# A change to a kernel

A Trainium2 kernel in raw Bass. Each change is traced through the code before it is run; then its result is given, and at the end why.

## The inputs

From the reference program:

~~~python
D_MODEL = 2048
BATCH = 1
SEQ = 1024
DEPTH = 1
CHUNK = 64
LEFT_CHUNKS = 8
N_BAND = LEFT_CHUNKS + 1
HEAD_DIM = 128
D_MIX = D_MODEL
D_A = D_MIX // 2
D_B = D_MIX - D_A
H_A = D_A // HEAD_DIM
H_B = D_B // HEAD_DIM
REL_CLIP = 128
H_IDX = 8
D_IDX = 64
TOPK_MAX = 256
Q_BLOCK = 128
D_PLE = 256
ROPE_THETA = 10000.0
LN_EPS = 1e-5
NEG = -1e30
ALPHA = (2.0 * DEPTH) ** 0.25
BETA = (8.0 * DEPTH) ** -0.25
SPLIT_SIZES = (D_A, D_A, D_A, D_A, D_B, HEAD_DIM, HEAD_DIM, D_B, H_IDX * D_IDX, D_IDX, H_IDX)
V_PARTS = (2, 6)
D_IN = sum(SPLIT_SIZES)
SPLIT_IDX = tuple(int(v) for v in np.cumsum(SPLIT_SIZES)[:-1])
kernel_name = 'hybrid_chunk_relpos_dsa_deepnorm'
_drawn_inputs = setup_inputs
def setup_inputs(seed: int = 0) -> dict:
    key = jax.random.key(seed)
    ks = jax.random.split(key, 14)
    f32 = jnp.float32
    x = jax.random.normal(ks[0], (BATCH, SEQ, D_MODEL), f32)
    p = jax.random.normal(ks[1], (DEPTH, BATCH, SEQ, D_PLE), f32)
    start = jax.random.randint(ks[2], (BATCH, 1), 0, 4096, dtype=jnp.int32)
    positions = start + jnp.arange(SEQ, dtype=jnp.int32)[None, :]
    col_scale = jnp.concatenate([jnp.full((n,), BETA if i in V_PARTS else 1.0, f32)
                                 for i, n in enumerate(SPLIT_SIZES)])
    w_in = jax.random.normal(ks[3], (DEPTH, D_MODEL, D_IN), f32) * (D_MODEL ** -0.5) * col_scale
    b_in = 0.01 * jax.random.normal(ks[4], (DEPTH, D_IN), f32)
    rel_bias = 0.2 * jax.random.normal(ks[5], (DEPTH, H_A, 2 * REL_CLIP + 1), f32)
    w_out = jax.random.normal(ks[6], (DEPTH, D_MIX, D_MODEL), f32) * (D_MIX ** -0.5) * BETA
    w_ple = jax.random.normal(ks[7], (DEPTH, D_PLE, D_MODEL), f32) * (D_PLE ** -0.5) * BETA
    w_ple_gate = jax.random.normal(ks[8], (DEPTH, D_MODEL, D_MODEL), f32) * (D_MODEL ** -0.5)
    b_ple_gate = 0.01 * jax.random.normal(ks[9], (DEPTH, D_MODEL), f32)
    ln_g = 1.0 + 0.02 * jax.random.normal(ks[10], (DEPTH, D_MODEL), f32)
    ln_b = 0.01 * jax.random.normal(ks[11], (DEPTH, D_MODEL), f32)
    return {'x': x, 'p': p, 'positions': positions, 'w_in': w_in, 'b_in': b_in, 'rel_bias': rel_bias,
            'w_out': w_out, 'w_ple': w_ple, 'w_ple_gate': w_ple_gate, 'b_ple_gate': b_ple_gate,
            'ln_g': ln_g, 'ln_b': ln_b}
def setup_inputs(seed=0):
    import zlib
    import numpy as np
    out = dict(_drawn_inputs(seed))
    spreads = {}
    factors = {'b_in': 8.0,
     'rel_bias': 8.0,
     'w_out': 3.039,
     'b_ple_gate': 54.87,
     'ln_g': 8.197,
     'ln_b': 16.649}
    for name, (base, spread) in spreads.items():
        noise = np.random.default_rng([zlib.crc32(name.encode()), seed]).standard_normal(out[name].shape)
        drawn = base * np.exp(spread * noise) if base else spread * noise
        out[name] = __import__('jax').numpy.asarray(drawn.astype(out[name].dtype))
    for name, factor in factors.items():
        out[name] = (out[name] * factor).astype(out[name].dtype)
    return out
~~~

## The kernel

This version passes the check below. Parts that the changes do not touch are left out, as marked.

~~~python
from contextlib import ExitStack
import numpy as np
import concourse.bass as bass
from concourse import mybir
F32 = mybir.dt.float32
F32R = mybir.dt.float32r
BF16 = mybir.dt.bfloat16
I32 = mybir.dt.int32
ALU = mybir.AluOpType
ACT = mybir.ActivationFunctionType
P = 128
SEQ = 1024
D_MODEL = 2048
# ... lines 14 to 17 left out
H_A = 8
# ... lines 19 to 29 left out
KT = D_MODEL // P
ST = SEQ // P
HALF = SEQ // 2
COL = 512
# ... lines 34 to 51 left out
class Store:
    def __init__(self, nc, ctx):
        self.nc, self.ctx = nc, ctx
    def sb(self, name, shape, dt=F32):
        return self.ctx.enter_context(self.nc.sbuf_tensor(name, shape, dt))
    def ps(self, name, shape):
        return self.ctx.enter_context(self.nc.psum_tensor(name, shape, F32))
class Chain:
    def __init__(self, eng, sem):
        self.eng, self.sem, self.n, self.base = eng, sem, 0, 0
# ... lines 62 to 71 left out
    def leave(self, count):
        assert self.n == self.per, self.n
# ... lines 74 to 80 left out
def rotary_argument(nc, step, ang, turns, arg, quarter, sign, before=None):
    step(nc.vector.tensor_scalar(turns, ang, 1.0 / (2 * np.pi), quarter, ALU.mult, ALU.add))
    step(nc.vector.tensor_scalar(turns, turns, ROUND, -ROUND, ALU.add, ALU.add))
    if before is not None:
        before()
    step(nc.vector.scalar_tensor_tensor(arg, turns, -TWO_PI_1, ang, ALU.mult, ALU.add))
    step(nc.vector.scalar_tensor_tensor(arg, turns, -TWO_PI_2, arg, ALU.mult, ALU.add))
    step(nc.vector.scalar_tensor_tensor(arg, turns, -TWO_PI_3, arg, ALU.mult, ALU.add))
    if quarter:
        step(nc.vector.tensor_scalar(arg, arg, 0.5 * np.pi, None, ALU.add))
# ... lines 91 to 93 left out
def load_index_phase(nc, block, sem, m, io):
    with ExitStack() as ctx:
        st = Store(nc, ctx)
        RAW, PART = 2, 4
        w_raw = st.sb("iw_raw", [P, RAW, 4, P])
        w_hi = st.sb("iw_hi", [P, PART, 4, P], F32R)
        w_lo = st.sb("iw_lo", [P, PART, 4, P], F32R)
        ki_hi = st.sb("ki_hi", [P, SEQ], F32R)
        ki_lo = st.sb("ki_lo", [P, SEQ], F32R)
        w_idx = st.sb("w_idx", [P, ST, H_IDX])
# ... lines 104 to 110 stand in the diff
        pos, ang, turns, rest = (m.scores[:, n * SEQ:(n + 1) * SEQ] for n in range(4))
        pos_i = rest.bitcast(I32)
        proj = [st.ps(f"i_proj{n}", [P, 2, COL]) for n in range(2)]
        dots = [st.ps(f"i_dots{n}", [P, 2, COL]) for n in range(2)]
        x_ps = [dots[g // 2][:, g % 2, :].rearrange("p (k q) -> p k q", k=4) for g in range(4)]
# ... lines 116 to 122 stand in the diff
        rel_in, rel_ok, rel_out = sem("rel_in"), sem("rel_ok"), sem("rel_out")
        raw_in = [sem("iw_in0"), sem("iw_in1")]
        hi_ok, lo_ok, chunk_used = sem("iw_hi_ok"), sem("iw_lo_ok"), sem("iw_used")
        plain_ok, rope_steps, roped, part_hi, part_lo = (
            sem("i_plain_ok"), sem("i_rope_steps"), sem("i_roped"), sem("i_part_hi"), sem("i_part_lo"))
        ki_both, wi_turned, wi_ok = sem("ki_both"), sem("wi_turned"), sem("wi_ok")
        dots_ok, relu_ok, score_ok, corner_ok = sem("dots_ok"), sem("relu_ok"), sem("score_ok"), sem("corner_ok")
        x_rows = io["x"].rearrange("(t p) d -> t p d", p=P)
        tables = [(m.sin_i, 0.0), (m.cos_i, 0.25)]
# ... lines 132 to 140 stand in the diff
        m.index_scored = score_ok, len(steps)
        def parts(t, h):
            at, low, high = slice(h * COL, (h + 1) * COL), slice(0, D_IDX), slice(D_IDX, P)
            if t == 0:
                return [(low, ki_hi[low, at], ki_lo[low, at])]
            return [(low, qi[0][low, at], qi[0][high, at]), (high, qi[1][high, at], qi[1][low, at])]
# ... lines 147 to 155 stand in the diff
                    sp.wait_ge(lo_ok, k - RAW + 1)
                sp.dma_start(w_raw[:, k % RAW, :, 0:n], w_rows[k % 4, :, :, c0:c0 + n]).then_inc(raw_in[k % RAW], 16)
            for s in range(ST):
                x_tile(s)
                if s in (2, 4):
                    w_chunk(s - 2)
# ... lines 162 to 168 stand in the diff
            sp.wait_ge(rel_ok, 1)
            sp.dma_start(io["rel_pad"][:, 0:3 * P - 1], rel[:, 0:3 * P - 1]).then_inc(rel_out, 16)
            sp.wait_ge(rel_out, 16)
            pad = io["rel_pad"]
            sp.dma_start(io["rel_skew"], bass.AP(tensor=pad.tensor, offset=pad.offset + P - 1,
                                                 ap=[[3 * P, H_A], [-1, P], [1, 2 * P]])).then_inc(rel_out, 16)
            sp.wait_ge(rel_out, 32)
        @block.gpsimd
        def _(pool):
            nc.gpsimd.memset(m.ident, 0.0).then_inc(ident_zero, 1)
            pool.wait_ge(ident_zero, 1)
            nc.gpsimd.affine_select(out=m.ident, in_=m.ident, compare_op=ALU.not_equal, fill=1.0, base=0,
                                    pattern=[[-1, P]], channel_multiplier=1).then_inc(ident_ok, 1)
            for k in range(4 * TILES):
                n = cols[k // 4][1]
                pool.wait_ge(hi_ok, k + 1)
                nc.gpsimd.tensor_tensor(w_lo[:, k % PART, :, 0:n], w_raw[:, k % RAW, :, 0:n],
                                        f(w_hi[:, k % PART, :, 0:n]), ALU.subtract).then_inc(lo_ok, 1)
        @block.tensor
# ... lines 188 to 197 stand in the diff
                return matmul3(nc, proj[t % 2][0:n, h, :], w_hi[:, c % PART, k % 4, 0:n], w_lo[:, c % PART, k % 4, 0:n],
                               m.x_hi[:, k, at], m.x_lo[:, k, at], k == 0, k == KT - 1)
            with pe.Fori(0, ST // 4) as i:
                for j in range(2):
                    for g in range(4):
                        turn_group(i * 2 + j, j, 16 * (i + 1), g)
            for n in range(4 * (ST // 2)):
                s, g = ST // 2 + n // 4, n % 4
                turn_group(s, s % 2, 16 * (s // 2 + 1), g)
                if n == 0:
                    pe.wait_ge(x_free, 4 * (ST // 2 + 1))
                if n % 4 == 0:
                    pe.wait_ge(lo_ok, n // 4 + 1)
                product(0, n, 0)
            pe.wait_ge(small_in, 64)
            nc.tensor.transpose(b_ps, b_row[:], m.ident[0:BIAS_COLS, 0:BIAS_COLS]).then_inc(b_turned, 1)
            def dot(n):
                t, hh, b = steps[n]
                if n == 0:
                    pe.wait_ge(ki_both, 32)
# ... lines 218 to 224 stand in the diff
                    pe.wait_ge(part_lo, 2 * t + 4)
# ... lines 226 to 232 stand in the diff
            pe.wait_ge(x_free, 4 * (ST + 1))
            for t in range(TILES):
                if t >= 2:
                    pe.wait_ge(plain_ok, 2 * t - 2)
                if t == 1:
                    pe.wait_ge(b_ok, 1)
                for k in range(KT):
                    c = 4 * t + k // 4
                    for n in range(PER_TILE):
                        if t >= 2 and STEP_AT[n] == k:
                            dot((t - 2) * PER_TILE + n)
# ... lines 244 to 250 left out
                if t == 1:
                    pe.wait_ge(plain_ok, 2)
                    for h in range(2):
                        for j in range(4):
                            last = nc.tensor.transpose(w_ps[:, h, bass.ts(j, H_IDX)], plain[D_IDX:KW, h, bass.ts(j, P)],
                                                       m.ident[D_IDX:KW, D_IDX:KW])
                        last.then_inc(wi_turned, 1)
            for n in range(3 * PER_TILE, 4 * PER_TILE):
                dot(n)
        @block.scalar
        def _(act):
# ... lines 262 to 267 left out
            def x_parts(first, end):
                with act.Fori(first, end) as i:
                    for j in range(2):
                        s = i * 2 + j
                        for g in range(4):
                            act.wait_ge(x_turned, 4 * s + g + 1)
                            nc.scalar.copy(m.x_hi[:, 4 * g:4 * g + 4, bass.ds(s * P, P)], x_ps[g]).then_inc(x_hi_ok, 1)
            def split_hi(k):
                n = cols[k // 4][1]
                act.wait_ge(raw_in[k % RAW], 16 * (k // RAW + 1))
                if k >= PART:
                    act.wait_ge(chunk_used, k - PART + 1)
                nc.scalar.copy(w_hi[:, k % PART, :, 0:n], w_raw[:, k % RAW, :, 0:n]).then_inc(hi_ok, 1)
            def table(n):
                act.wait_ge(rest_ok, n + 1)
                nc.scalar.activation(tables[n][0], rest, ACT.Sin).then_inc(tab_ok, 1)
# ... lines 284 to 290 stand in the diff
            split_hi(0)
            split_hi(1)
            x_parts(ST // 4, ST // 4 + 1)
            split_hi(2)
            split_hi(3)
            x_parts(ST // 4 + 1, ST // 2)
            for t in range(TILES):
# ... lines 298 to 304 stand in the diff
                            if STEP_AT[j] // 4 == c:
                                relu((t - 2) * PER_TILE + j)
                bias = m.kw_bias if t == 0 else m.b_col[:, COL_QI + t - 1:COL_QI + t]
                act.wait_ge(chunk_used, 4 * (t + 1))
                if t < TILES - 1:
                    split_hi(4 * t + 7)
                if t == 0:
                    table(0)
                    table(1)
                if t == 0:
                    act.wait_ge(small_in, 64)
                if t == 1:
                    act.wait_ge(b_ok, 1)
                for h in range(2):
                    if t == 1:
                        act.wait_ge(part_lo, h + 1)
                        act.wait_ge(wi_turned, h + 1)
                    elif t:
                        act.wait_ge(part_lo, 2 * t - 1 + h)
                    nc.scalar.activation(plain[0:n, h, :], proj[t % 2][0:n, h, :], ACT.Identity, bias=bias[0:n, :])
                    for q in range(n // 32):
                        o = q ^ 1
# ... lines 327 to 332 stand in the diff
                        act.wait_ge(dots_ok, (t - 1) * PER_TILE)
                    for rows, hi, _ in parts(t, h):
                        last = nc.scalar.copy(hi, plain[rows, h, :])
                    last.then_inc(part_hi, 1)
            for n in range(3 * PER_TILE, 4 * PER_TILE):
                relu(n)
        @block.vector
        def _(dve):
            dve.sem_inc(x_free, 4)
            with dve.Fori(0, ST // 2) as i:
                for j in range(2):
                    s = i * 2 + j
                    for g in range(4):
                        dve.wait_ge(x_hi_ok, 4 * s + g + 1)
                        part = (slice(None), slice(4 * g, 4 * g + 4), bass.ds(s * P, P))
                        nc.vector.tensor_tensor(m.x_lo[part], x_ps[g], f(m.x_hi[part]), ALU.subtract).then_inc(x_free, 1)
# ... lines 349 to 351 left out
            dve.wait_ge(small_in, 64)
            tc.link(nc.vector.tensor_copy(pos, pos_i))
            tc.link(nc.vector.tensor_scalar(ang, pos, m.rotary[:, 0:1], None, ALU.mult))
            for n, (_, quarter) in enumerate(tables):
                rotary_argument(nc, tc.link, ang, turns, rest, quarter, m.rotary[:, 2:3], (lambda: dve.wait_ge(tab_ok, 1)) if n else None) \
                    .then_inc(rest_ok, 1)
            dve.wait_ge(rel_in, 16)
            nc.vector.tensor_copy(rel[:, 0:P - 1], rel[:, P - 1:P].to_broadcast([H_A, P - 1])).then_inc(rel_ok, 1)
            ch = Chain(dve, rope_steps)
            def score(n):
# ... lines 362 to 368 stand in the diff
                    nc.vector.tensor_scalar(at, d, wi, None, ALU.mult).then_inc(score_ok, 1)
                    return
                dve.wait_ge(score_ok, n if hh else n - PER_TILE + 2)
                nc.vector.scalar_tensor_tensor(at, d, wi, at, ALU.mult, ALU.add).then_inc(score_ok, 1)
            for t in range(TILES):
                r = D_IDX if t == 0 else P
                for h in range(2):
                    at = slice(h * COL, (h + 1) * COL)
                    dve.wait_ge(plain_ok, 2 * t + h + 1)
                    if t == 0 and h == 0:
                        dve.wait_ge(tab_ok, 2)
                    ch.step(nc.vector.tensor_tensor(plain[0:r, h, :], plain[0:r, h, :], m.cos_i[0:r, at], ALU.mult))
                    ch.link(nc.vector.tensor_tensor(swapped[0:r, h, :], swapped[0:r, h, :], m.sin_i[0:r, at], ALU.mult))
                    nc.vector.tensor_tensor(plain[0:r, h, :], plain[0:r, h, :], swapped[0:r, h, :], ALU.add).then_inc(roped, 1)
                    dve.wait_ge(part_hi, 2 * t + h + 1)
                    for rows, hi, lo in parts(t, h):
                        last = nc.vector.tensor_tensor(lo, plain[rows, h, :], f(hi), ALU.subtract)
# ... lines 386 to 391 left out
                if t:
                    for n in range((t - 1) * PER_TILE, t * PER_TILE):
                        score(n)
            for b in range(FIRST_PICKED, ST):
                end = SCORE_AT[b] + (b + 1) * P
                dve.wait_ge(score_ok, 4 * PER_TILE)
                nc.vector.memset(m.scores[0:CHUNK, end - CHUNK:end], NEG).then_inc(corner_ok, 1)
            dve.wait_ge(corner_ok, ST - FIRST_PICKED)
def gate_phase(nc, block, sem, m, io):
    with ExitStack() as ctx:
        st = Store(nc, ctx)
# ... lines 403 to 413 left out
        NP, NG = D_PLE // P, KT
        CH = NP + NG
        BLOCKS = D_MODEL // COL
# ... lines 417 to 431 left out
        def _(sp):
# ... lines 433 to 436 left out
            with sp.Fori(0, BLOCKS) as i:
                for c in range(CH):
                    sp.wait_ge(lo_ok, i * CH + c + 1)
                    rows = io["w_ple"][c * P:(c + 1) * P] if c < NP else io["w_pg"][(c - NP) * P:(c - NP + 1) * P]
                    sp.dma_start(w_raw[:, c % SLOTS, :], rows[:, bass.ds(i * COL, COL)]).then_inc(raw_in[c % SLOTS], 16)
                    if c == SLOTS:
                        sp.wait_ge(bank_free, (i + 1) * ST)
                        sp.dma_start(bias[:], io["b_pg"][bass.ds(i * COL, COL)].partition_broadcast(P)).then_inc(bias_in, 16)
        @block.gpsimd
        def _(pool):
            pool.sem_inc(lo_ok, SLOTS)
            with pool.Fori(0, BLOCKS) as i:
                for c in range(CH):
                    pool.wait_ge(hi_ok, i * CH + c + 1)
                    nc.gpsimd.tensor_tensor(w_lo[:, c % SLOTS, :], w_raw[:, c % SLOTS, :], f(w_hi[:, c % SLOTS, :]),
                                            ALU.subtract).then_inc(lo_ok, 1)
        @block.tensor
        def _(pe):
# ... lines 455 to 461 stand in the diff
                    last = nc.tensor.transpose(bank[s][:, bass.ts(k, P)], p_row[:, s, bass.ts(k, P)], m.ident)
                last.then_inc(p_turned, 1)
            pe.wait_ge(p_lo_ok, ST)
            with pe.Fori(0, BLOCKS) as i:
                for c in range(CH):
                    pe.wait_ge(lo_ok, i * CH + c + 1 + SLOTS)
                    for s in range(ST):
                        at = bass.ts(s, P)
                        if c == 0:
                            pe.wait_ge(bank_free, i * ST + s + 1)
# ... lines 472 to 488 left out
        def _(act):
            def split_hi(i, c):
                c, i = c % CH, i + c // CH
                act.wait_ge(raw_in[c % SLOTS], 16 * (i * (CH // SLOTS) + c // SLOTS + 1))
                old = c - SLOTS
                if old % CH == NP - 1:
                    act.wait_ge(ple_done, (i + old // CH + 1) * ST)
                elif old % CH == CH - 1:
                    if not (isinstance(i, int) and i == 0):
                        act.wait_ge(gate_done, i * ST)
                elif old >= 0 or not (isinstance(i, int) and i == 0):
                    before = (i + old // CH) * len(counted) + counted.index(old % CH) + 1
                    act.wait_ge(chunk_used, before)
                nc.scalar.copy(w_hi[:, c % SLOTS, :], w_raw[:, c % SLOTS, :]).then_inc(hi_ok, 1)
            def column_block(i, last):
                for c in range(CH):
                    if c + 2 < CH or not last:
                        split_hi(i, c + 2)
# ... lines 507 to 512 left out
                for s in range(ST + 1):
# ... lines 514 to 516 left out
                    if s and s % 2 == 0:
                        act.wait_ge(bank_free, i * ST + ST + s)
                        act.dma_start(out_cols[:, s - 2:s, bass.ds(i * COL, COL)], term[:, s - 2:s, :]).then_inc(term_out[s // 2 - 1], 16)
            act.wait_ge(*m.index_scored)
            for s in range(ST):
                act.wait_ge(p_turned, s + 1)
                nc.scalar.copy(pt_hi[:, :, bass.ts(s, P)], bank[s][:, 0:NP * P].rearrange("p (k q) -> p k q", k=NP)) \
                    .then_inc(p_hi_ok, 1)
            split_hi(0, 0)
            split_hi(0, 1)
# ... lines 527 to 531 left out
        def _(dve):
            dve.sem_inc(bank_free, ST)
            for s in range(ST):
                dve.wait_ge(p_hi_ok, s + 1)
                part = (slice(None), slice(None), bass.ts(s, P))
# ... lines 537 to 550 left out
            def column_block(i, pick):
                pick()
                dve.wait_ge(bias_in, 16 * (i + 1))
                for s in range(ST + 1):
                    if s < ST:
                        dve.wait_ge(gate_done, i * ST + s + 1)
                        nc.vector.tensor_tensor(bank[s][:], bank[s][:], bias[:], ALU.add).then_inc(biased, 1)
# ... lines 558 to 600 left out
def heads_phase(nc, block, sem, m, io):
    with ExitStack() as ctx:
        st = Store(nc, ctx)
# ... lines 604 to 622 left out
        proj = m.proj
# ... lines 624 to 627 left out
        v_tiles = lambda v, r: v[:, bass.ts(r, COL)].rearrange("p (t d) -> p t d", d=P)
# ... lines 629 to 647 left out
        A_TURN, B_TURN = 4 * PER, 2 * PER
# ... lines 649 to 658 left out
        def turn_b(j, last=False):
            tiles = [] if last else [("q", COL_QB + 1 + j, True), ("g", COL_GB + 1 + j, False)]
            c0 = (H_A + 1) * A_TURN
            return Turn(tiles, H_A + j, "B", j * B_TURN + c0, j * (B_TURN // SLOTS) + c0 // SLOTS,
# ... lines 663 to 699 left out
        def _(sp):
            sp.wait_ge(*m.masks_done)
            def run(t, more):
                for c in range(PER * len(t.tiles)):
# ... lines 704 to 709 left out
                    sp.dma_start(w_raw[:, c % SLOTS, :, :], w_rows[c % PER, :, :, bass.ds(tile * P, P)]) \
                        .then_inc(raw_in[c % SLOTS], 16)
                    if c == 4 and t.group == "A" and not ropes(t, "q"):
                        h = 0 if t.head is None else t.head + 1
                        wait(sp, band_ok, h)
                        sp.dma_start(toeplitz, io["rel_skew"][bass.ds(h, 1), :, :].rearrange("h p n -> p (h n)")) \
# ... lines 716 to 757 left out
        def _(pe):
            def scores(t, b):
# ... lines 760 to 767 left out
                for c0, c1 in zip(cuts, cuts[1:]):
                    at = slice(first * P + c0 - start, first * P + c1 - start)
                    last = matmul3(nc, s_ps[:, c0:c1], q_hi[:, bass.ts(b, P)], q_lo[:, bass.ts(b, P)], k_hi[:, at], k_lo[:, at],
                                   True, True)
                last.then_inc(s_ok, 1)
            def turn_round(t, rnd, src_tiles):
                wait(pe, turned_lo, rnd)
                for j, i in enumerate(src_tiles):
                    last = nc.tensor.transpose(t_ps[:, bass.ts(j, P)], prob[:, bass.ts(i, P)], m.ident)
                last.then_inc(turned, 1)
            def pv(t, b):
# ... lines 779 to 782 left out
                for i in range(n):
                    v_at = bass.ts(first + i, P)
# ... lines 785 to 787 left out
            def out_product(t, k):
                pe.wait_ge(o_lo_ok, k + 1)
                pe.wait_ge(y_lo_ok, k + 1)
                for s in range(HALF // P):
# ... lines 792 to 795 left out
                    last = matmul3(nc, proj[s // 2][:, bass.ts(s % 2, COL)], y_hi[:, k, bass.ts(s, P)], y_lo[:, k, bass.ts(s, P)],
                                   o_hi[:, k % 2, :], o_lo[:, k % 2, :], k == 0, k == KT - 1)
                last.then_inc(o_used, 1)
            def run(t, more):
                for pos in positions(t):
# ... lines 801 to 841 left out
                    for h in range(2):
                        at = slice(h * COL, (h + 1) * COL)
                        last = matmul3(nc, proj[tile % 2][:, at], w_hi[:, c % SLOTS, pos % KC, :], w_lo[:, c % SLOTS, pos % KC, :],
# ... lines 845 to 855 left out
        def _(act):
            def split_hi(t, c):
                act.wait_ge(raw_in[c % SLOTS], (t.raw0 + (c // SLOTS + 1)) * 16)
                wait(act, chunk_used, t.chunk0 + (c - SLOTS + 1))
                nc.scalar.copy(w_hi[:, c % SLOTS, :, :], w_raw[:, c % SLOTS, :, :]).then_inc(hi_ok, 1)
# ... lines 861 to 876 left out
            def run(t, more):
                for pos in positions(t):
# ... lines 879 to 882 left out
                    if pos == gate_at(t) and t.head is not None:
# ... lines 884 to 886 left out
                        nc.scalar.activation(gate[:], proj[1][:], ACT.Sigmoid, bias=m.b_col[:, bass.ds(col, 1)]).then_inc(gate_sig, 1)
# ... lines 888 to 891 left out
                    if t.head is not None and pos < ATTEND:
# ... lines 893 to 901 left out
                        if pos in EXP_AT:
# ... lines 903 to 906 left out
                            c0 = score_at(w)
                            nc.scalar.activation(prob[:, 0:w], s_ps[:, c0:c0 + w], ACT.Exp, bias=low[:, b:b + 1], scale=-1.0,
                                                 accum_out=total[:, b:b + 1]).then_inc(exp_ok, 1)
                    for role in "qk":
# ... lines 911 to 913 left out
                        bias = m.b_col[:, bass.ds(col, 1)]
                        done = role_at(t, role)
                        for h in range(2):
                            at = slice(h * COL, (h + 1) * COL)
                            number = 2 * (role == "k") + h
                            if ropes(t, role):
                                read, _, split = ROPE[role][h]
                                if pos == read:
                                    act.wait_ge(part_lo, t.parts0 + number)
                                    hold(act, chunk_used, t.chunk0 + done // KC)
                                    nc.scalar.activation(plain, proj[done // KT - 1][:, at], ACT.Identity, bias=bias)
                                    for lo, hi in ((0, 64), (64, 0)):
                                        last = nc.scalar.activation(swapped[lo:lo + 64, :], proj[done // KT - 1][hi:hi + 64, at],
# ... lines 927 to 932 left out
                            elif pos == PLAIN[role][h][0]:
# ... lines 934 to 936 left out
                                nc.scalar.activation(part(role, h)[0], proj[done // KT - 1][:, at], ACT.Identity, bias=bias) \
                                    .then_inc(part_hi, 1)
                    if has(t, "v"):
                        done = role_at(t, "v")
                        r0 = t.round0 + (0 if t.head is None else HEAD_ROUNDS)
                        if pos == done + 1:
                            wait(act, turned, r0)
                            hold(act, chunk_used, t.chunk0 + done // KC)
                            nc.scalar.activation(prob[:], proj[0][:], ACT.Identity, bias=m.b_col[:, bass.ds(t.tiles[2][1], 1)]) \
# ... lines 946 to 951 left out
                    if pos % KC == 1 and pos < KT * len(t.tiles):
                        c = pos // KC + LEAD
                        if c < PER * len(t.tiles) or more:
                            split_hi(t, c)
# ... lines 956 to 959 left out
                elif t.head is not None:
                    act.dma_start(io["y"][bass.ds(t.head, 1), :, :].rearrange("h p s -> p (h s)"), gate[:]).then_inc(y_out, 16)
# ... lines 962 to 967 left out
        def _(dve):
# ... lines 969 to 971 left out
            def run(t, more):
                for pos in positions(t):
# ... lines 974 to 979 left out
                    if pos == gate_at(t) + (1 if t.tiles else 0) and t.head is not None:
                        dve.wait_ge(gate_sig, t.head + 1)
                        col = COL_GA + t.head if t.group == "A" else t.head + (COL_GB - H_A)
                        nc.vector.scalar_tensor_tensor(gate[:], proj[1][:], m.b_col[:, bass.ds(col, 1)], gate[:], ALU.add, ALU.mult) \
                            .then_inc(gate_ok, 1)
                    if t.head is not None and pos < ATTEND:
                        if pos in PV_AT:
# ... lines 987 to 991 left out
                            nc.vector.tensor_tensor(pv_low[:], o_ps[:, 0:P], pv_low[:], ALU.add).then_inc(pv_steps, 1)
                            dve.wait_ge(pv_steps, blocks_before(t, b) * 2 + 2)
                            nc.vector.tensor_tensor(gate[:, bass.ts(b, P)], pv_low[:], gate[:, bass.ts(b, P)], ALU.mult) \
# ... lines 995 to 1002 left out
                        if pos in QK_AT:
# ... lines 1004 to 1013 left out
                            nc.vector.tensor_tensor_reduce(out=scored, in0=scored, in1=bias, scale=-SCALE, scalar=3e38,
                                                           op0=ALU.add, op1=ALU.min, accum_out=low[:, b:b + 1]).then_inc(low_ok, 1)
# ... lines 1016 to 1022 left out
                    for role in "qk":
# ... lines 1024 to 1027 left out
                        for h in range(2):
# ... lines 1029 to 1031 left out
                            if ropes(t, role):
                                _, rotate, split = ROPE[role][h]
                                if pos == rotate:
# ... lines 1035 to 1039 left out
                                    nc.vector.tensor_tensor(plain, plain, swapped, ALU.add).then_inc(roped, 1)
# ... lines 1041 to 1043 left out
                            elif pos == PLAIN[role][h][1]:
                                dve.wait_ge(part_hi, t.parts0 + (number + 1))
                                nc.vector.scalar_tensor_tensor(lo, proj[done // KT - 1][:, at], m.b_col[:, bass.ds(col, 1)], f(hi),
                                                               ALU.add, ALU.subtract).then_inc(part_lo, 1)
# ... lines 1048 to 1065 left out
PASSES = 2 * D_MODEL // COL
# ... lines 1067 to 1076 left out
def out_phase(nc, block, sem, m, io):
    with ExitStack() as ctx:
        st = Store(nc, ctx)
        RAW, SLOTS, STAGES = 4, 4, 3
        NS, NQ = HALF // P, D_MODEL // COL
        row = st.sb("row", [P, NS, D_MODEL])
        stage = st.sb("stage", [P, STAGES, COL])
        w_raw = st.sb("ow_raw", [P, RAW, COL])
        ln_g, ln_b = st.sb("ln_g", [P, D_MODEL]), st.sb("ln_b", [P, D_MODEL])
        w_hi = st.sb("ow_hi", [P, SLOTS, COL], F32R)
        w_lo = st.sb("ow_lo", [P, SLOTS, COL], F32R)
        stats = st.sb("stats", [P, NS, NQ, 6])
        mean_var = st.sb("mean_var", [P, NS, 2])
        dev = st.sb("dev", [P, NS, 4])
        odd_bank = [st.ps(f"o_bank{n}", [P, COL])[:] for n in range(NS)]
        even_bank = [m.proj[s // 2][:, bass.ts(s % 2, COL)] for s in range(NS)]
        y_hi, y_lo = m.x_hi, m.x_lo
        raw_in = [sem(f"ow_in{n}") for n in range(RAW)]
        stage_in = [sem(f"stage_in{n}") for n in range(STAGES)]
        hi_ok, lo_ok, chunk_used, out_done, bank_free = (
            sem("ow_hi_ok"), sem("ow_lo_ok"), sem("ow_used"), sem("out_done"), sem("o_bank_free"))
        y_hi_ok, stage_used = sem("y_hi_ok"), sem("stage_used")
# ... lines 1099 to 1105 stand in the diff
        plain = [c for c in order if not held(c)]
        counted = [c for c in plain if c[1] < KT - 1]
        FIRST_ROW_K = RAW - 1
        PAIR = 2 * KT
        PAIR_COUNTED = 2 * KT - HELD - 1
        x_item = lambda half, j: j if half == 0 else 2 * KT - 1 + j
        y_item = lambda k: KT + k
        w_rows = io["w_out"].rearrange("(k p) n -> k p n", p=P)
        rows_of = lambda t, half, s: t.rearrange("(h s p) n -> h s p n", h=2, p=P)[half, s]
        def parts(c):
# ... lines 1116 to 1119 left out
        def _(sp):
# ... lines 1121 to 1125 left out
            for n, (q, k) in enumerate(order):
                if n >= RAW:
                    sp.wait_ge(lo_ok, n - RAW + 1)
                sp.dma_start(w_raw[:, n % RAW, :], w_rows[k, :, bass.ts(q % NQ, COL)]).then_inc(raw_in[n % RAW], 16)
# ... lines 1130 to 1134 left out
                if q == 1 and FIRST_ROW_K <= k < FIRST_ROW_K + NS:
                    s = k - FIRST_ROW_K
                    sp.dma_start(row[:, s, :], rows_of(io["gate_term"], 0, s)).then_inc(term_in[s], 16)
                behind = k - FIRST_ROW_K
                for j in (range(max(0, 2 * behind), max(0, 2 * behind + 2)) if q == 1 and behind < FIRST_ROW_K else [k] if q in (1, NQ + 2) else []):
                    half = q // NQ
                    item(x_item(half, j), rows_of(io["x"], half, j // NQ)[:, bass.ts(j % NQ, COL)])
                if q == 2 and k < KT - 1:
                    item(y_item(k), io["y"][k, :, HALF:])
                if q == 3 and k == 0:
                    sp.dma_start(ln_g[:], io["ln_g"].partition_broadcast(P)).then_inc(ln_in, 16)
                    sp.dma_start(ln_b[:], io["ln_b"].partition_broadcast(P)).then_inc(ln_in, 16)
                for s in range(NS):
                    if q == NQ and k == 5 + 2 * s:
                        sp.wait_ge(ln_ok, s + 1)
                        sp.dma_start(rows_of(io["out"], 0, s), row[:, s, :]).then_inc(row_out[s], 16)
                    if q == NQ + 1 and k == 2 * s:
                        sp.wait_ge(row_out[s], 16)
# ... lines 1153 to 1159 stand in the diff
                sp.wait_ge(row_out[s], 48)
        @block.gpsimd
        def _(pool):
            def split_lo(n, c, raw):
                pool.wait_ge(hi_ok, n)
                hi, lo = parts(c)
                nc.gpsimd.tensor_tensor(lo, w_raw[:, raw, :], f(hi), ALU.subtract).then_inc(lo_ok, 1)
            pool.wait_ge(*m.y_staged_split)
            with pool.Fori(0, len(first_half) // SLOTS) as i:
                for c in range(SLOTS):
                    split_lo(i * SLOTS + (c + 1), first_half[c], c % RAW)
# ... lines 1171 to 1177 stand in the diff
                    nc.gpsimd.tensor_tensor(row[:, s, at], row[:, s, at], ln_b[:, at], ALU.add).then_inc(ln_ok, 1)
        @block.tensor
        def _(pe):
            def product(bank, c, s, release):
                half, k = c[0] // NQ, c[1]
                at = bass.ts(half * NS + s, P)
                hi, lo = parts(c)
                last = matmul3(nc, bank[s], y_hi[:, k, at], y_lo[:, k, at], hi, lo, k == 0, k == KT - 1)
                if k == KT - 1:
                    last.then_inc(out_done, 1)
                elif release:
                    last.then_inc(chunk_used, 1)
            def one_pass(q, chunks_before, free_before, in_order):
                bank = even_bank if q % 2 == 0 else odd_bank
                for k in range(KT):
# ... lines 1193 to 1196 left out
                    for s in range(NS):
                        if k == 0 and free_before is not None:
                            pe.wait_ge(bank_free, free_before + (s + 1))
                        if q == 1 and k == 0 and s == NS - 1:
                            pe.wait_ge(*m.last_y)
                        product(bank, c, s, s == NS - 1)
                if held((q, KT - 1)):
                    for s in range(NS):
# ... lines 1205 to 1210 left out
            one_pass(3, 0, NS, first_half)
            pe.wait_ge(stage_used, y_item(KT - 2) + 1)
            with pe.Fori(0, 2) as i:
                one_pass(NQ, i * PAIR + len(first_half), i * 2 * NS + 2 * NS, pass_pair(NQ))
                one_pass(NQ + 1, i * PAIR + len(first_half), i * 2 * NS + 3 * NS, pass_pair(NQ))
        @block.scalar
        def _(act):
            def split_hi(n, c):
                act.wait_ge(raw_in[n % RAW], 16 * (n // RAW + 1))
                q, k = c
                if held(c):
                    act.wait_ge(out_done, (q - 2) * NS)
                elif plain.index(c) >= SLOTS:
                    old = plain[plain.index(c) - SLOTS]
                    if old in counted:
                        act.wait_ge(chunk_used, counted.index(old) + 1)
                    else:
                        act.wait_ge(out_done, old[0] * NS)
                nc.scalar.copy(parts(c)[0], w_raw[:, n % RAW, :]).then_inc(hi_ok, 1)
            def root(half, s):
                act.wait_ge(root_in, half * NS + s + 1)
                nc.scalar.activation(dev[:, s, 1:2], dev[:, s, 0:1], ACT.Sqrt).then_inc(root_ok, 1)
            for n, (q, k) in enumerate(order):
# ... lines 1234 to 1237 left out
                split_hi(n, (q, k))
                if q == NQ and k in (2, 4, 6, 8):
                    root(0, (2, 4, 6, 8).index(k))
            for s in range(NS):
                root(1, s)
                act.wait_ge(scale_ok, s + 1)
                for h in range(2):
                    at = bass.ts(h, D_MODEL // 2)
                    nc.scalar.activation(row[:, s, at], row[:, s, at], ACT.Identity, bias=dev[:, s, 3:4], scale=dev[:, s, 2:3]) \
                        .then_inc(unit_ok, 1)
        @block.vector
        def _(dve):
            ch = Chain(dve, ln_steps)
            def add_x(half, j):
                n = x_item(half, j)
                at = row[:, j // NQ, bass.ts(j % NQ, COL)]
                dve.wait_ge(stage_in[n % STAGES], 16 * (n // STAGES + 1))
                nc.vector.scalar_tensor_tensor(at, stage[:, n % STAGES, :], ALPHA, at, ALU.mult, ALU.add).then_inc(stage_used, 1)
# ... lines 1256 to 1260 left out
            def add_y(q, s):
                at = row[:, s, bass.ts(q % NQ, COL)]
                if q:
                    dve.wait_ge(out_done, (q - 1) * NS + s + 1)
                dve.wait_ge(term_in[s], 16 * (q // NQ + 1))
                bank = even_bank if q % 2 == 0 else odd_bank
                nc.vector.tensor_tensor(at, bank[s], at, ALU.add).then_inc(bank_free, 1)
            def add_pass(q):
                for s in range(NS):
                    add_y(q, s)
                dve.wait_ge(bank_free, (q + 1) * NS)
            def row_stats(s, cols):
                for c in cols:
                    ch.step(nc.vector.bn_stats(stats[:, s, c, :], row[:, s, bass.ts(c, COL)]))
            def deviation(s):
                ch.wait()
                ch.link(nc.vector.bn_aggr(mean_var[:, s, :], stats[:, s, :, :]))
                nc.vector.tensor_scalar(dev[:, s, 0:1], mean_var[:, s, 1:2], LN_EPS, None, ALU.add).then_inc(root_in, 1)
            def one_over_root(half, s):
                dve.wait_ge(root_ok, half * NS + s + 1)
                ch.link(nc.vector.reciprocal(dev[:, s, 2:3], dev[:, s, 1:2]))
            def normalise(s):
                one_over_root(0, s)
                halves = [bass.ts(h, D_MODEL // 2) for h in range(2)]
                for at in halves:
                    ch.step(nc.vector.scalar_tensor_tensor(row[:, s, at], row[:, s, at], mean_var[:, s, 0:1], ln_g[:, at],
                                                           ALU.subtract, ALU.mult))
                ch.wait()
                nc.vector.scalar_tensor_tensor(row[:, s, :], row[:, s, :], dev[:, s, 2:3], ln_b[:], ALU.mult, ALU.add) \
                    .then_inc(ln_ok, 1)
            dve.wait_ge(*m.first_pass_done)
            for s in range(NS):
# ... lines 1293 to 1301 left out
            for s in range(NS):
# ... lines 1303 to 1305 left out
            for s in range(NS + 1):
                if s < NS:
# ... lines 1308 to 1315 left out
            dve.wait_ge(stage_used, x_item(1, KT - 1) + 1)
            add_pass(NQ + 2)
            for s in range(NS):
                row_stats(s, range(NQ - 1))
            def scale_row(s):
                for h in range(2):
                    at = bass.ts(h, D_MODEL // 2)
                    dve.wait_ge(unit_ok, 2 * s + h + 1)
                    nc.vector.tensor_tensor(row[:, s, at], row[:, s, at], ln_g[:, at], ALU.mult).then_inc(scaled, 1)
            for s in range(NS):
                add_y(PASSES - 1, s)
# ... lines 1327 to 1338 stand in the diff
        def sem(name):
            return ctx.enter_context(nc.semaphore(name))
        top = Store(nc, ctx)
        m.x_hi = top.sb("x_hi", [P, KT, SEQ], F32R)[:]
        m.x_lo = top.sb("x_lo", [P, KT, SEQ], F32R)[:]
        until_out = ExitStack()
        st = Store(nc, until_out)
        m.ident = st.sb("ident", [P, P])[:]
        m.b_col = st.sb("b_col", [P, BIAS_COLS])[:]
        m.kw_bias = st.sb("kw_bias", [KW, 1])[:]
        m.rotary = st.sb("rotary", [P, 4])[:]
# ... lines 1350 to 1352 left out
        with ExitStack() as until_picked:
            m.scores = Store(nc, until_picked).sb("scores", [P, SCORE_COLS])[:]
            load_index_phase(nc, block, sem, m, io)
            gate_phase(nc, block, sem, m, io)
        m.proj = [top.ps("proj0", [P, SEQ]), top.ps("proj1", [P, SEQ])]
# ... lines 1358 to 1367 left out
def kernel(x, p, positions, w_in, b_in, rel_bias, w_out, w_ple, w_ple_gate, b_ple_gate, ln_g, ln_b):
    import concourse.bacc as bacc
    from concourse.bass_utils import run_bass_kernel_spmd
    arrays = {
        "x": x.reshape(SEQ, D_MODEL), "p": p.reshape(SEQ, D_PLE), "positions": positions.reshape(SEQ),
        "w_in": w_in.reshape(D_MODEL, D_IN), "b_in": b_in.reshape(D_IN), "rel_bias": rel_bias.reshape(H_A, N_REL),
        "w_out": w_out.reshape(D_MODEL, D_MODEL), "w_ple": w_ple.reshape(D_PLE, D_MODEL),
        "w_pg": w_ple_gate.reshape(D_MODEL, D_MODEL), "b_pg": b_ple_gate.reshape(D_MODEL),
        "ln_g": ln_g.reshape(D_MODEL), "ln_b": ln_b.reshape(D_MODEL), "rotary": rotary_constants(),
# ... lines 1377 to 1379 left out
    for name, a in arrays.items():
        a = np.ascontiguousarray(a)
        feeds[f"in_{name}"] = a
        io[name] = nc.dram_tensor(f"in_{name}", a.shape, mybir.dt.from_np(a.dtype), kind="ExternalInput").ap()
    for name, shape in {"gate_term": (SEQ, D_MODEL), "rel_pad": (H_A, 3 * P), "rel_skew": (H_A, P, 2 * P),
                        "y": (H_A + H_B, HEAD_DIM, SEQ)}.items():
        io[name] = nc.dram_tensor(f"scratch_{name}", shape, F32, kind="Internal").ap()
    io["out"] = nc.dram_tensor("out_dram", (SEQ, D_MODEL), F32, kind="ExternalOutput").ap()
# ... lines 1388 to 1390 left out
~~~

## The check

Each version is built for the chip and then run in the instruction-level simulator with its race detector on. The run must end, and the outputs must be finite and agree with the reference within bounds. A version can fail by a data race, a semaphore race, a deadlock, NaN or inf, wrong values, a read of memory that it has not written, or a refusal by the build. The simulator fills memory that was never written with NaN and refuses most reads of bytes that still belong to an earlier tile.

## Change 1, to the kernel above

~~~diff
--- before.py
+++ after.py
@@ -104,7 +104,7 @@
         b_row = st.sb("b_row", [BIAS_COLS, P])
         rel = st.sb("rel", [H_A, 3 * P])
         with ExitStack() as rows:
-            x_row = Store(nc, rows).sb("x_row", [P, 2, D_MODEL])
+            x_row = Store(nc, rows).sb("x_row", [P, 4, D_MODEL // 2])
         qi = [st.sb("qi_even", [P, SEQ], F32R), st.sb("qi_odd", [P, SEQ], F32R)]
         plain = st.sb("i_plain", [P, 2, COL])
         swapped = st.sb("i_swapped", [P, 2, COL])
@@ -116,7 +116,7 @@
         b_ps = proj[1][:, 0, 0:BIAS_COLS]
         w_ps = dots[1]
         ident_zero, ident_ok = sem("ident_zero"), sem("ident_ok")
-        x_in = [sem("x_in0"), sem("x_in1")]
+        x_in = [sem(f"x_in{n}") for n in range(4)]
         small_in, b_turned, b_ok = sem("small_in"), sem("b_turned"), sem("b_ok")
         x_turned, x_hi_ok, x_free = sem("x_turned"), sem("x_hi_ok"), sem("x_free")
         tab_steps, rest_ok, tab_ok = sem("tab_steps"), sem("rest_ok"), sem("tab_ok")
@@ -132,9 +132,14 @@
         TILES = 5
         cols = [(COL_KW, KW)] + [((COL_QI + t) * P, P) for t in range(4)]
         w_rows = io["w_in"].rearrange("(c k p) n -> c p k n", k=4, p=P)
+        EARLY = (8, 9)
         steps = [(t, hh, b) for t in range(4) for b in range(FIRST_PICKED, ST) for hh in range(2)]
         PER_TILE = len(steps) // 4
         STEP_AT = list(range(KT - 10, KT - 2)) + [KT - 3, KT - 2, KT - 1, KT - 1]
+        LAST_STEPS = 3 * PER_TILE
+        assert LAST_STEPS % 6 == 0
+        def dots_of(n):
+            return dots[n % 2] if n < LAST_STEPS else (dots + [proj[1]])[n % 3]
         m.index_weights_used = chunk_used, 4 * TILES
         m.index_proj_read = plain_ok, 2 * TILES
         m.index_dots_done = dots_ok, len(steps)
@@ -147,9 +152,10 @@
         @block.sync
         def _(sp):
             def x_tile(s):
-                if s >= 2:
-                    sp.wait_ge(x_free, 4 * s)
-                sp.dma_start(x_row[:, s % 2, :], x_rows[s]).then_inc(x_in[s % 2], 16)
+                for n in (2 * s, 2 * s + 1):
+                    if n >= 4:
+                        sp.wait_ge(x_free, 4 + 2 * (n - 4 + 1))
+                    sp.dma_start(x_row[:, n % 4, :], x_rows[s][:, bass.ts(n % 2, D_MODEL // 2)]).then_inc(x_in[n % 4], 16)
             def w_chunk(k):
                 c0, n = cols[k // 4]
                 if k >= RAW:
@@ -162,7 +168,7 @@
                     w_chunk(s - 1)
             for k in range(4, 4 * TILES):
                 w_chunk(k)
-                if k == 7:
+                if k == max(EARLY):
                     sp.wait_ge(part_lo, 2)
                     sp.dma_start(f(ki_hi[D_IDX:P, :]), f(ki_hi[0:D_IDX, :])).then_inc(ki_both, 16)
                     sp.dma_start(f(ki_lo[D_IDX:P, :]), f(ki_lo[0:D_IDX, :])).then_inc(ki_both, 16)
@@ -188,10 +194,11 @@
         def _(pe):
             pe.wait_ge(ident_ok, 1)
             def turn_group(s, j, x_count, g):
-                pe.wait_ge(x_in[j], x_count)
+                slot = 2 * j + g // 2
+                pe.wait_ge(x_in[slot], x_count)
                 pe.wait_ge(x_free, 4 * s + g + 1)
                 for k in range(4):
-                    last = nc.tensor.transpose(x_ps[g][:, k, :], x_row[:, j, bass.ts(4 * g + k, P)], m.ident)
+                    last = nc.tensor.transpose(x_ps[g][:, k, :], x_row[:, slot, bass.ts(4 * (g % 2) + k, P)], m.ident)
                 last.then_inc(x_turned, 1)
             def product(t, k, h):
                 c, n, at = 4 * t + k // 4, cols[t][1], slice(h * COL, (h + 1) * COL)
@@ -218,7 +225,7 @@
                 if n == 1:
                     pe.wait_ge(wi_ok, 1)
                 if n >= 2:
-                    pe.wait_ge(score_ok, n - 1)
+                    pe.wait_ge(score_ok, n - 1 if n < LAST_STEPS + 2 else n - 2)
                 if n % PER_TILE == 0:
                     pe.wait_ge(part_lo, 2 * t + 3)
                 if b == ST // 2 and hh == 0:
@@ -226,7 +233,7 @@
                 rows, at = slice(D_IDX * hh, D_IDX * hh + D_IDX), slice(b * P, b * P + P)
                 for c0 in range(0, (b + 1) * P, COL):
                     c1 = min(c0 + COL, (b + 1) * P)
-                    out = dots[n % 2][:, c0 // COL, 0:c1 - c0]
+                    out = dots_of(n)[:, c0 // COL, 0:c1 - c0]
                     nc.tensor.matmul(out, qi[hh][:, at], ki_hi[:, c0:c1], start=True, stop=False)
                     last = nc.tensor.matmul(out, qi[hh][rows, at], ki_lo[rows, c0:c1], start=False, stop=True)
                 last.then_inc(dots_ok, 1)
@@ -284,7 +291,7 @@
             def relu(n):
                 _, _, b = steps[n]
                 w = (b + 1) * P
-                d = dots[n % 2][:].rearrange("p a c -> p (a c)")[:, 0:w]
+                d = dots_of(n)[:].rearrange("p a c -> p (a c)")[:, 0:w]
                 act.wait_ge(dots_ok, n + 1)
                 nc.scalar.activation(d, d, ACT.Relu, scale=D_IDX ** -0.5).then_inc(relu_ok, 1)
             x_parts(0, ST // 4)
@@ -298,7 +305,7 @@
                 n = cols[t][1]
                 for c in range(4):
                     k = 4 * t + c + 3
-                    if c and k < 4 * TILES:
+                    if c and max(EARLY) < k < 4 * TILES or k < min(EARLY) and c:
                         split_hi(k)
                     if t >= 2:
                         for j in range(PER_TILE):
@@ -327,6 +334,9 @@
                         last = nc.scalar.activation(swapped[32 * q:32 * q + 32, h, :], proj[t % 2][32 * o:32 * o + 32, h, :],
                                                     ACT.Identity, bias=bias[32 * o:32 * o + 32, :])
                     last.then_inc(plain_ok, 1)
+                if t == 0:
+                    for k in EARLY:
+                        split_hi(k)
                 for h in range(2):
                     act.wait_ge(roped, 2 * t + h + 1)
                     if t >= 2 and h == 0:
@@ -362,7 +372,7 @@
                 t, hh, b = steps[n]
                 head, w = 2 * t + hh, (b + 1) * P
                 at = m.scores[:, SCORE_AT[b]:SCORE_AT[b] + w]
-                d = dots[n % 2][:].rearrange("p a c -> p (a c)")[:, 0:w]
+                d = dots_of(n)[:].rearrange("p a c -> p (a c)")[:, 0:w]
                 wi = w_idx[:, b, head:head + 1]
                 dve.wait_ge(relu_ok, n + 1)
                 if head == 0:
@@ -455,7 +465,7 @@
             for s in range(ST):
                 if s == 0:
                     pe.wait_ge(*m.index_proj_read)
-                if s == ST // 2:
+                if s == 2:
                     pe.wait_ge(*m.index_scored)
                 pe.wait_ge(p_in[s // 2], 16)
                 for k in range(NP):
@@ -1099,7 +1109,7 @@
         term_in = [sem(f"term_in{s}") for s in range(NS)]
         row_out = [sem(f"row_out{s}") for s in range(NS)]
         ln_in, ln_steps, root_in, root_ok, ln_ok = sem("ln_in"), sem("ln_steps"), sem("root_in"), sem("root_ok"), sem("ln_ok")
-        scale_ok, unit_ok, scaled = sem("scale_ok"), sem("unit_ok"), sem("scaled")
+        scale_ok, unit_ok, scaled, last_ok = sem("scale_ok"), sem("unit_ok"), sem("scaled"), sem("last_ok")
         held = lambda c: c[0] >= NQ and c[0] % 2 == 1 and c[1] >= KT - HELD
         first_half = [(q, k) for q in range(1, NQ) for k in range(KT)]
         order = first_half + pass_pair(NQ) + pass_pair(NQ + 2)
@@ -1153,7 +1163,10 @@
                         sp.dma_start(row[:, s, :], rows_of(io["gate_term"], 1, s)).then_inc(term_in[s], 16)
             for s in range(NS):
                 for h in range(2):
-                    sp.wait_ge(ln_ok, NS + 2 * s + h + 1)
+                    if s == NS - 1:
+                        sp.wait_ge(last_ok, h + 1)
+                    else:
+                        sp.wait_ge(ln_ok, NS + 2 * s + h + 1)
                     at = bass.ts(h, D_MODEL // 2)
                     sp.dma_start(rows_of(io["out"], 1, s)[:, at], row[:, s, at]).then_inc(row_out[s], 16)
             for s in range(NS):
@@ -1171,7 +1184,7 @@
             with pool.Fori(0, 2) as i:
                 for n, c in enumerate(pass_pair(NQ)):
                     split_lo(i * PAIR + (len(first_half) + n + 1), c, n % RAW)
-            for s in range(NS):
+            for s in range(NS - 1):
                 for h in range(2):
                     at = bass.ts(h, D_MODEL // 2)
                     pool.wait_ge(scaled, 2 * s + h + 1)
@@ -1327,12 +1340,16 @@
                 dve.wait_ge(bank_free, (PASSES - 1) * NS + s + 1)
                 row_stats(s, [NQ - 1])
                 deviation(s)
-                if s:
-                    scale_row(s - 1)
                 one_over_root(1, s)
                 nc.vector.scalar_tensor_tensor(dev[:, s, 3:4], mean_var[:, s, 0:1], -1.0, dev[:, s, 2:3], ALU.mult, ALU.mult) \
                     .then_inc(scale_ok, 1)
+                if s:
+                    scale_row(s - 1)
             scale_row(NS - 1)
+            for h in range(2):
+                at = bass.ts(h, D_MODEL // 2)
+                dve.wait_ge(scaled, 2 * (NS - 1) + h + 1)
+                nc.vector.tensor_tensor(row[:, NS - 1, at], row[:, NS - 1, at], ln_b[:, at], ALU.add).then_inc(last_ok, 1)
 def hybrid_layer_kernel(nc, io):
     m = Mem()
     with ExitStack() as ctx, nc.Block() as block:
~~~

### Trace

**Step 1. Hunks in order.**
- `x_row` becomes `[P, 4, D_MODEL // 2]`. The bytes stay at 2·2048·4 = 16384 per partition.
- `x_in` grows to four semaphores.
- `EARLY`, `LAST_STEPS` and `dots_of` are new. `dots_of` gives the last steps three PSUM buffers, `dots[0]`, `dots[1]` and `proj[1]`.
- `x_tile` issues two half-row DMAs with a new `x_free` wait.
- The `ki` copies move from k == 7 to k == 9.
- `turn_group` uses a slot `2 * j + g // 2`.
- The `score_ok` wait in `dot` changes, and `dot`, `relu` and `score` use `dots_of`.
- `split_hi(8)` and `split_hi(9)` move into tile 0, after `plain_ok`.
- In the gate phase the `index_scored` wait moves from s == 4 to s == 2.
- In the out phase `last_ok` is new, the final row's `ln_b` add moves from Pool to Vector, and `scale_row(s - 1)` moves later.

**Step 2. x slots, writer side.** Half-tile n goes to slot n % 4.
- At n = 4 (s = 2, half 0) the wait is `x_free` ≥ 4 + 2·1 = 6. The semaphore starts at 4, so tile 0 groups 0 and 1 are subtracted. Those groups read slot 0 only.
- At n = 5 the wait is 8, which is groups 2 and 3 of tile 0, slot 1.
- At n = 15 the wait is 4 + 2·12 = 28, which is tiles 0 to 5 complete. Its slot 3 held n = 11, the second half of tile 5.

`x_free` follows `x_hi_ok`, which follows `x_turned`, so the transposes that read the slot have completed.

**Step 3. x slots, reader side.** Tile s has j = s % 2.
- Group g = 3 of tile 5 has slot 2·1 + 1 = 3 and columns 4·1 + k, which is global block 12 + k. The DMA brought `bass.ts(1, 1024)`, so the block matches.
- The count `16 * (s // 2 + 1)` for s = 5 is 48. Slot 3 is filled by n = 3, 7 and 11, so the third fill is the one awaited.
- A fourth fill waits for `x_free`, so no two DMAs on one semaphore are in flight together. The Trainium skill's page on DMA: Bandwidth & Descriptors warns about exactly that sharing, and it does not arise.

**Step 4. Can the x loads block with the weight chunks?** `w_chunk(2)` on SP, after `x_tile(4)`, waits `lo_ok` 1. That needs `split_hi(0)`, which Scalar runs after `x_parts(0, 2)`, tiles 0 to 3. Those loads are all issued. `x_tile(4)` itself waits 14 and 16, which is tiles 0 to 2. Tiles 4 and 5 then follow `split_hi(1)`. There is no cycle.

**Step 5. Order of `split_hi`.** For t = 0, c = 1..3 gives k = 4, 5, 6; then 7 after `chunk_used` 4; then 8 and 9. For t = 1, k = 8 and 9 fail both halves of the condition and k = 10 passes; then 11. For t = 2 the order is 12, 13, 14, 15. For t = 3 it is 16, 17, 18, 19. For t = 4, k ≥ 20 and nothing runs. Each chunk is split once and in ascending order, so `hi_ok` and Pool's `hi_ok` ≥ k + 1 agree.

**Step 6. Does `split_hi(8)` deadlock?** It waits `raw_in[0]` ≥ 80 and `chunk_used` ≥ 5.
- SP: `w_chunk(8)` waits `lo_ok` 7 and `w_chunk(9)` waits `lo_ok` 8. Pool reaches 8 from `hi_ok` 8, already given. SP now stops for `part_lo` 2 only after `w_chunk(9)`, so chunk 9 is in flight before the stop. With the stop still at 7, Scalar would wait for chunk 8 while SP waited for `part_lo`; the move removes that.
- PE: `chunk_used` 5 and 6 need chunks 4 and 5 of t = 1. Their splits are done. `plain_ok` is awaited only for t ≥ 2 at the tile start, and the t = 1 wait on `plain_ok` 2 follows the k loop; Scalar has given 2 by then.
- PE at t = 1 also waits `b_ok`. Its increment is in lines left out. Those after the x loop on Vector (349 to 351) sit where `tc` must also be defined, ahead of the rotary work; the printed code shows no `b_ok` increment anywhere else, and this point stays partly unseen.

After 9, Scalar waits `roped`, Vector proceeds to `part_lo` 2, and SP copies `ki`.

**Step 7. Overwrites by chunks 8 and 9.** `w_hi` slot 0 held chunk 4; `chunk_used` 5 covers it. Pool's `w_lo` slot 0 write follows `hi_ok` 9, hence the same wait. `w_raw` slot 0 held chunk 6, covered by `lo_ok` 7. `dot(0)` still waits `ki_both` 32.

**Step 8. Third dot buffer: reuse counts.** `STEP_AT` has 12 entries, so PER_TILE = 12 and LAST_STEPS = 36, divisible by 6.
- n = 36 uses `dots[0]`, last used by 34, and waits 35 = scores 0..34 done.
- n = 37 uses `dots[1]`, last used by 35, and waits 36.
- n = 38 uses `proj[1]` and waits 36.
- n = 39 uses `dots[0]` after 36 and waits 37.
- n = 47 uses `proj[1]` after 44 and waits 45.

Every count covers the former user's score. `relu` and `score` pick the same buffer, and `proj[1]` has the same `[P, 2, COL]` shape.

**Step 9. Is `proj[1]` free at n = 38?** Its last product is tile 3, read by Scalar for `plain` and `swapped`. PE's tile 4 start waits only `plain_ok` 6, which does not cover tile 3. However `dot(36)` has n % 12 == 0 and waits `part_lo` 2·3 + 3 = 9. Vector's ninth `part_lo` comes after `dve.wait_ge(plain_ok, 9)`, and Scalar's queue is strict FIFO, so the tile 3 reads are finished. PE's later instructions inherit that. Each matmul group opens with `start=True` in its own bank, so stale written-bits do not enter.

**Step 10. Gate phase banks.** `proj` is allocated before `dots`, so banks 0 and 1 are `proj[0]`, and 2 and 3 are `proj[1]`. `bank[s]`'s own definition is left out, but the former threshold `ST // 2` fits that layout. s = 0 and 1 touch `proj[0]` after `plain_ok` 10; s = 2 waits `score_ok` 48 and covers `proj[1]`. Scalar still waits `index_scored` before reading. Without this move, s = 2 would collide with `relu`.

**Step 11. Out phase reorder.** At s = 1, `one_over_root(1, 1)` waits `root_ok` for Scalar's `root(1, 1)`, which follows its row 0 activations. Those need `scale_ok` 1, given at s = 0. `scale_row(0)` is not needed by them, so no cycle. The reciprocal is a `link`, and its uses elsewhere show a wait after the instruction, so the next read of `dev[..2:3]` is ordered.

**Step 12. Final row.** Pool now handles rows 0 to 2 and gives `ln_ok` 4 + 6 = 10; SP's largest `ln_ok` wait is 4 + 4 + 1 + 1 = 10. For row 3 Vector waits `scaled` 7 and 8, its own increments, before the in-place add, which closes the same-engine hazard. SP waits `last_ok` 1 and 2, one per half, and each output DMA reads only its half. `ln_b` was already read by Vector in `normalise`. All operands are SBUF float32. The change takes three more semaphores, two for `x_in` and one for `last_ok`.

**Step 13. Weighing.** No fault was found in the printed lines. The riskiest new access is `dot(38)` writing `proj[1]`, closed by `pe.wait_ge(part_lo, 2 * t + 3)` at n = 36. The remaining doubt is the unseen place of the `b_ok` increment. The forecast is a pass.

Verdict before the run: it passes the check (chance of passing: 88 in 100).

### Result

The version passed the check.

## Why change 1 passed

A near version deadlocked:

~~~text
DeadlockException: Deadlock detected!
simulate(): machine quiescent with 55 timeline(s) still parked — deadlock:
  core 0 I-1273: parked on SemWait { wait: SyncWait { sync_type: semaphore, id: 118, ant_name: Some("iw_in0"), wait_mode: sem_ge_imm, wait_value: Some(80), wait_reg: None }, receive_overhead_ns: 4 }
  core 0 I-150: parked on SemWait { wait: SyncWait { sync_type: semaphore, id: 120, ant_name: Some("iw_hi_ok"), wait_mode: sem_ge_imm, wait_value: Some(9), wait_reg: None }, receive_overhead_ns: 35 }
[cut]
~~~

From that version to this one:

~~~diff
--- before.py
+++ after.py
@@ -133,4 +133,5 @@
         cols = [(COL_KW, KW)] + [((COL_QI + t) * P, P) for t in range(4)]
         w_rows = io["w_in"].rearrange("(c k p) n -> c p k n", k=4, p=P)
+        EARLY = (8, 9)
         steps = [(t, hh, b) for t in range(4) for b in range(FIRST_PICKED, ST) for hh in range(2)]
         PER_TILE = len(steps) // 4
@@ -168,5 +169,5 @@
             for k in range(4, 4 * TILES):
                 w_chunk(k)
-                if k == 7:
+                if k == max(EARLY):
                     sp.wait_ge(part_lo, 2)
                     sp.dma_start(f(ki_hi[D_IDX:P, :]), f(ki_hi[0:D_IDX, :])).then_inc(ki_both, 16)
@@ -294,5 +295,4 @@
                 act.wait_ge(dots_ok, n + 1)
                 nc.scalar.activation(d, d, ACT.Relu, scale=D_IDX ** -0.5).then_inc(relu_ok, 1)
-            EARLY = (8, 9)
             x_parts(0, ST // 4)
             split_hi(0)
~~~

The rule comes from the code: chunks 8 and 9 must be on their way before Sync stops for `part_lo` 2, because Scalar now splits both before it produces the tile 0 parts.

In this version, Sync reaches `if k == max(EARLY):` only after issuing chunk 9. Scalar's `split_hi(8)` and `split_hi(9)` can then finish, Scalar goes on to `part_hi`, Vector to `part_lo` 2, and Sync's wait is met.

The near version had `if k == 7:`. Sync stopped with chunk 8 unissued. Scalar stood in `split_hi(8)`, ahead of the `part_hi` increments that Vector awaits with `dve.wait_ge(part_hi, 2 * t + h + 1)`. The message agrees: I-1273 waits for `iw_in0` at 80, which is 16 · (8 // 2 + 1), the fifth fill of slot 0 (chunks 0, 2, 4, 6, 8). I-150 waits for `iw_hi_ok` at 9, which is Pool waiting for chunk 8. Sync's wait on `part_lo` is not in the part of the message printed, so that link is read from the code.

The kernel before the change also stopped at 7. It was safe because chunk 8 was split in tile 1, after Scalar's tile 0 `part_hi`.

On a chip. No chip run of this version is shown, and a pass in the simulator leaves that open.

The trace in hindsight. The forecast was right. Step 6 decided it: it named "With the stop still at 7, Scalar would wait for chunk 8 while SP waited for `part_lo`", of which the near run's message shows the wait for chunk 8; Sync's wait is read from the code.

Step 6 left the `b_ok` increment open; the pass settles for the simulator that no deadlock lies there. Step 8 takes PER_TILE = 12 from the length of `STEP_AT`, while `FIRST_PICKED` is left out. Step 9 relies on the `part_lo` increment, step 10 on `bank[s]` and step 11 on `Chain`, all in left-out lines. Step 10's collision of s = 2 with `relu` under the old threshold is not run.

To carry over. When an engine's work on a later chunk is moved ahead of a result that the loading queue waits for, check that the queue issues that chunk's load before it stops for that result.
